# A change to a kernel

A Trainium2 kernel in raw Bass. Each change is traced through the code before it is run; then its result is given, and at the end why.

## The inputs

From the reference program:

~~~python
D_MODEL = 1024
BATCH = 1
SEQ = 512
DEPTH = 2
DEC_BATCH = 1
DEC_SEQ = 64
PAST_LEN = 256
CHUNK = 64
Q_BLOCK = 128
N_HEADS = 8
Q_LORA = 256
KV_LORA = 128
NOPE_DIM = 64
ROPE_DIM = 32
V_DIM = 64
QK_DIM = NOPE_DIM + ROPE_DIM
ATTN_W = N_HEADS * V_DIM
POOL_W = D_MODEL - ATTN_W
POOL_WINDOWS = (2, 4, 8, 16)
POOL_GROUPS = len(POOL_WINDOWS)
POOL_GC = POOL_W // POOL_GROUPS
POOL_HIST = max(POOL_WINDOWS) - 1
IN_W = Q_LORA + KV_LORA + ROPE_DIM + POOL_W
MIX_W = ATTN_W + POOL_W
D_FF = 128 * ((8 * D_MODEL // 3 + 127) // 128)
N_EXPERTS = 8
TOP_K = 2
D_EXPERT = D_FF // 2
N_DENSE = (DEPTH + 1) // 2
N_MOE = DEPTH // 2
ROPE_THETA = 10000.0
EPS = 1e-6
ATTN_SCALE = QK_DIM ** -0.5
NEG_INF = -1e30
kernel_name = 'hymba_mla_pool_stream_step'
~~~

The reference program's inputs, by name, type and shape:

~~~text
x_prompt: float32 [1, 512, 1024]
x_sample: float32 [1, 64, 1024]
c_prompt: float32 [1, 1024]
c_sample: float32 [1, 1024]
cache_ckv: float32 [2, 1, 256, 128]
cache_krope: float32 [2, 1, 256, 32]
state_pool: float32 [2, 1, 15, 512]
g_mix: float32 [2, 1024]
g_ffn: float32 [2, 1024]
w_ada: float32 [2, 1024, 6144]
b_ada: float32 [2, 6144]
w_in: float32 [2, 1024, 928]
g_q_lat: float32 [2, 256]
g_kv_lat: float32 [2, 128]
w_uq: float32 [2, 256, 768]
w_ukv: float32 [2, 128, 1024]
g_qn_nope: float32 [2, 64]
g_qn_rope: float32 [2, 32]
g_kn_nope: float32 [2, 64]
g_kn_rope: float32 [2, 32]
w_pool: float32 [2, 4, 128, 128]
pool_scale: float32 [2, 512]
w_out: float32 [2, 1024, 1024]
w_ffn_gate: float32 [1, 1024, 2816]
w_ffn_up: float32 [1, 1024, 2816]
w_ffn_down: float32 [1, 2816, 1024]
w_router: float32 [1, 1024, 8]
b_router: float32 [1, 8]
w_exp_gate: float32 [1, 8, 1024, 1408]
w_exp_up: float32 [1, 8, 1024, 1408]
w_exp_down: float32 [1, 8, 1408, 1024]
~~~

## The kernel

This version passes the check below. Parts that the changes do not touch are left out, as marked.

~~~python
import math
from contextlib import ExitStack
import concourse.bass as bass
from concourse import mybir
ALU = mybir.AluOpType
ACT = mybir.ActivationFunctionType
F32 = mybir.dt.float32
U32 = mybir.dt.uint32
F32R = mybir.dt.float32r
AX = mybir.AxisListType
P = 128
D = 1024
KD = D // P
T_P, T_S = 512, 64
T = T_P + T_S
HALF = T // 2
DEPTH = 2
# ... lines 18 to 21 left out
NOPE, ROPE, VD = 64, 32, 64
# ... lines 23 to 31 left out
GRP_T = 3
# ... lines 33 to 35 left out
MOE_SLOTS = 6
MOE_SLOT = 2048
# ... lines 38 to 46 left out
TILES = [(t * P, min(P, T - t * P)) for t in range((T + P - 1) // P)]
KEYS = T_P + PAST + T_S
KTILES = [(t * P, min(P, KEYS - t * P)) for t in range((KEYS + P - 1) // P)]
NT, NKT = len(TILES), len(KTILES)
EXT = HIST + T_P + HIST + T_S
S_AT = HIST + T_P
SLOTS = 5
SLOT = 2 * KF * P
# ... lines 55 to 114 left out
def build(nc, d, o):
    with ExitStack() as ctx:
        def sb(name, shape, dt=F32):
            return ctx.enter_context(nc.sbuf_tensor(name, shape, dt))
        def sem(name):
            return ctx.enter_context(nc.semaphore(name))
        PS = ctx.enter_context(nc.psum_tensor("PS", [P, 8, 512], F32))
        big = sb("big", [P, SLOTS * SLOT + KD * T])
# ... lines 123 to 130 left out
        mod = sb("mod", [P, DEPTH, 48, 2])
        amod = sb("amod", [P, DEPTH, 2, KD, 2])
        ident = sb("ident", [P, P])
# ... lines 134 to 142 left out
        cs, ptab, glat, pscale, iota8, before, econst, tok_id, iota, grow, br = [packed(name) for name, _ in PACK[:-1]]
# ... lines 144 to 149 left out
        tw = sb("tw", [P, NT, 4])
# ... lines 151 to 157 left out
        slot_tok = sb("slot_tok", [P, N_LIST * GRP_T], U32)
        group_tok = sb("group_tok", [P, GRP_T], U32)
        tabf = sb("tabf", [P, 16])
# ... lines 161 to 165 left out
        zeros = sb("zeros", [P, D // 8])
# ... lines 167 to 173 left out
        found0 = work[:, V_END:V_END + GRP_T * NT * P].rearrange("p (g t n) -> p g t n", g=GRP_T, t=NT)
# ... lines 175 to 197 left out
        bada = msb("bada", [P, DEPTH, 48])
# ... lines 199 to 212 left out
        dw_hi, dw_lo = dsb("dw_hi", [P, 2, D]), dsb("dw_lo", [P, 2, D])
        mid_hi, mid_lo = dsb("mid_hi", [P, KF, T]), dsb("mid_lo", [P, KF, T])
        dw3_hi, dw3_lo = [v[:, KF - 2:KF, :].rearrange("p k t -> p (k t)")[:, 0:D] for v in (mid_hi, mid_lo)]
# ... lines 216 to 218 left out
        w_hi = sb("w_hi", [P, 3, MOE_SLOT], F32R)
        w_lo = sb("w_lo", [P, 3, MOE_SLOT], F32R)
        hg_hi = sb("hg_hi", [P, KD, GRP], F32R)
        hg_lo = sb("hg_lo", [P, KD, GRP], F32R)
        mt_hi = sb("mt_hi", [P, KF, GRP], F32R)
        mt_lo = sb("mt_lo", [P, KF, GRP], F32R)
        expert_ring = big[:, 0:MOE_SLOTS * MOE_SLOT].rearrange("p (s n) -> p s n", s=MOE_SLOTS)
        rest = big[:, MOE_SLOTS * MOE_SLOT:]
        mg = rest[:, 0:GRP_T * D].rearrange("p (b t n) -> p b t n", b=2, t=GRP_T)
# ... lines 228 to 236 stand in the diff
        past_in = sem("past_in")
        out_sem = sem("stored")
        slot_full = [sem(f"slot_full{i}") for i in range(SLOTS)]
        expert_full = [sem(f"expert_full{i}") for i in range(MOE_SLOTS)]
        setup = sem("setup")
        gains_set = sem("gains_set")
        silu_c = sem("silu_c")
        ada_done, row_done, modT_done, mod_done, amod_done = sem("ada_done"), sem("row_done"), sem("modT_done"), sem("mod_done"), sem("amod_done")
        lat_in, mod_in = [sem("lat_in0"), sem("lat_in1")], sem("mod_in")
        c_in, c_cleared, wpool_in = sem("c_in"), sem("c_cleared"), sem("wpool_in")
        tab_done = sem("tab_done")
        squared, ssum_done, ms_done, rms_done, hn_done = sem("squared"), sem("ssum_done"), sem("ms_done"), sem("rms_done"), sem("hn_done")
        rinv_done, rb_done = sem("rinv_done"), sem("rb_done")
        h_prompt, h_sample = sem("h_prompt"), sem("h_sample")
        z_done, z_stat, zn_done, lat_T, lat_done = sem("z_done"), sem("z_stat"), sem("zn_done"), sem("lat_T"), sem("lat_done")
        kr_done = sem("kr_done")
        u_done, u_copied, win_done, d_done, pool_done, pool_copied = (
            sem("u_done"), sem("u_copied"), sem("win_done"), sem("d_done"), sem("pool_done"), sem("pool_copied"))
        qk_done, qk_sq, qk_sum, qk_rms, qk_norm, krc_done, qk_T, qk_copied = (
            sem("qk_done"), sem("qk_sq"), sem("qk_sum"), sem("qk_rms"), sem("qk_norm"), sem("krc_done"), sem("qk_T"), sem("qk_copied"))
        v_copied = sem("v_copied")
        s_done, max_done, exp_done, rsum_done, pT_done, pT_copied, pv_done, o_copied = (
            sem("s_done"), sem("max_done"), sem("exp_done"), sem("rsum_done"), sem("pT_done"), sem("pT_copied"), sem("pv_done"), sem("o_copied"))
        mask_in = sem("mask_in")
        y_done, x_done = sem("y_done"), sem("x_done")
        silu_done, mid_done, acc_done = (
            sem("silu_done"), sem("mid_done"), sem("acc_done"))
        h_split_hi, h_split_lo, dw_split_hi, dw_split_lo, mid_split_hi, mid_split_lo, dense_unit = (
            sem("h_split_hi"), sem("h_split_lo"), sem("dw_split_hi"), sem("dw_split_lo"), sem("mid_split_hi"), sem("mid_split_lo"),
            sem("dense_unit"))
        lg_done, top_done, tw_done, picked_done, rank_done, pos_done, tab_ready = (
            sem("lg_done"), sem("top_done"), sem("tw_done"), sem("picked_done"), sem("rank_done"), sem("pos_done"), sem("tab_ready"))
        rows_T, rows_copied, rows_stored, scattered, list_in = (
            sem("rows_T"), sem("rows_copied"), sem("rows_stored"), sem("scattered"), sem("list_in"))
        wr_in, lg_copied, found0_done, list0_done, tok0_done = (
            sem("wr_in"), sem("lg_copied"), sem("found0_done"), sem("list0_done"), sem("tok0_done"))
        zero_set, y_cleared, first_in = sem("zero_set"), sem("y_cleared"), [sem(f"first_in{t}") for t in range(GRP_T)]
        gathered, gtok_done, g_T, g_hi, g_lo = sem("gathered"), sem("gtok_done"), sem("g_T"), sem("g_hi"), sem("g_lo")
        hi_done, lo_done, unit_done = sem("hi_done"), sem("lo_done"), sem("unit_done")
# ... lines 276 to 281 stand in the diff
        y_dst = nc.dram_tensor("y_slots", ((N_LIST - 1) * GRP, D), F32, kind="Internal").ap()
        list_dst = nc.dram_tensor("slot_list", (N_LIST * GRP, 1), U32, kind="Internal").ap()
        def dense_buffers(g):
            return (dw3_hi, dw3_lo) if g == 2 else (dw_hi[:, g % 2, :], dw_lo[:, g % 2, :])
        def dense_half(u):
            if u < 2 * KF:
                return u // 2, u % 2 * D, D
# ... lines 289 to 297 left out
        class Chain:
            def __init__(self, eng, s):
                self.eng, self.s, self.n = eng, s, 0
            def step(self, ins):
                ins.then_inc(self.s, 1)
                self.n += 1
# ... lines 304 to 306 left out
        def _(sp):
# ... lines 308 to 326 left out
            def fill_ada(n):
                fill("ada", n, d["ada"][n // ADA_PARTS, n % ADA_PARTS], 2 * D)
            def fill_projections(l):
# ... lines 330 to 332 left out
                fill("u0", l, d["w_u"][l, 0], 2 * D)
                fill("u1", l, d["w_u"][l, 1], 2 * D)
# ... lines 335 to 346 left out
            sp.dma_start(ident[:], d["ident"]).then_inc(c_in, 16)
# ... lines 348 to 366 left out
            for n in range(2 * ADA_PARTS + 2, ADA_JOBS * ADA_PARTS):
# ... lines 368 to 370 left out
                if n == FIRST_A + 4:
                    store_caches(0)
                    fill("o0", 0, d["w_o"][0, 0], 2 * D)
            for j in range(1, 4):
                fill(f"o{j}", 0, d["w_o"][0, j], 2 * D)
            for e in range(N_DENSE_PARTS):
                for c in range(EXP_N):
                    fill("dense", e * EXP_N + c, d["w_gu"][e, c] if c < KF else d["w_dn"][e, c - KF], 2 * D if c < KF else SLOT)
# ... lines 379 to 390 left out
            for j in range(4):
                fill(f"o{j}", 1, d["w_o"][1, j], 2 * D)
            sp.wait_ge(zero_set, 2)
            sp.dma_start(y_dst.rearrange("(p g) (h n) -> p (g h) n", p=P, h=8),
                         zeros[:].unsqueeze(1).to_broadcast([P, 8 * (N_LIST - 1) * GRP_T, D // 8])).then_inc(y_cleared, 16)
# ... lines 396 to 406 left out
            for u in range(MOE_SLOTS):
                if u == 4:
                    for t, (at, n) in enumerate(TILES):
# ... lines 410 to 412 left out
                    sp.wait_ge(first_in[GRP_T - 1], 16)
                for s_ in range(u * MOE_SLOT // SLOT, ((u + 1) * MOE_SLOT - 1) // SLOT + 1):
# ... lines 415 to 426 left out
            for j in range(MAX_OVER):
                with sp.If(n_over > j):
                    e = sp.value_load(tab[0:1, 10 + j:11 + j], min_val=0, max_val=N_EXP - 1)
                    for u in range(UNITS_G):
                        expert_unit(e, u, (N_EXP + j) * UNITS_G + u - MOE_SLOTS + 1)
            for u in range(2):
# ... lines 433 to 438 stand in the diff
        def _(pe):
            def have(kind, n):
                pe.wait_ge(slot_full[SLOT_OF[kind, n]], 16 * FILL_OF[kind, n])
                return SLOT_OF[kind, n]
            def keep_clock(bank, count):
                for _ in range(count):
                    pe.matmul(PS[:, bank, 0:P], ident[:], ident[:], start=True, stop=True)
            def rms_sum(n):
# ... lines 447 to 449 left out
                if n == 2:
                    pe.wait_ge(acc_done, KD * N_DENSE_PARTS - 2)
                    keep_clock(0, 10)
                elif n:
                    pe.wait_ge(x_done, KD * (n // 2) + KD - 2)
                    keep_clock(4, 10)
# ... lines 456 to 459 left out
                if n:
                    keep_clock(0 if n == 2 else 4, 2)
            def rms_spread(n):
                pe.wait_ge(rinv_done, n + 1)
                for t in range(NORM_N):
                    at = t % 3 * NORM_T
                    mm = pe.matmul(PS[:, RMS_BANK[n] + t // 3, at:at + NORM_T], rms[:, 1, t:t + 1].to_broadcast([NORM_T, P]), ident[0:NORM_T, 0:NORM_T],
                                   start=True, stop=True)
                mm.then_inc(rb_done, 1)
                if n:
                    keep_clock(0 if n == 2 else 4, 6)
            def ada_turn(job):
                pe.wait_ge(row_done, job + 1)
                for b in range(2):
                    mm = pe.transpose(PS[:, 7, (2 + b) * P:(3 + b) * P], modrow[:, b * P:(b + 1) * P], ident[:])
                mm.then_inc(modT_done, 1)
            def ada_chunk(n):
# ... lines 477 to 480 left out
                for q in range(2):
                    k = 2 * part + q
                    for j in range(4):
                        at = q * D + j * ADA_W
# ... lines 485 to 494 left out
            def mixer(l):
                def latents(t):
                    at, n = TILES[t]
# ... lines 498 to 513 left out
                def latents_turn(t):
                    at, n = TILES[t]
# ... lines 516 to 713 left out
            def turn_rows():
# ... lines 715 to 732 left out
                for k in range(KD):
                    pe.wait_ge(h_prompt, KD * (2 * DEPTH - 1) + k + 1)
                    pe.wait_ge(h_sample, KD * (2 * DEPTH - 1) + k + 1)
# ... lines 736 to 752 left out
                for g in range(GRP_T):
                    list_tile(g)
                pe.wait_ge(rows_copied, NT)
                keep_clock(4, 24)
            def turn_first(t):
# ... lines 758 to 760 left out
                for k in range(KD):
                    mm = pe.matmul(PS[:, FIRST_BANK[t] + k // 4, (k % 4) * P:(k % 4 + 1) * P], hg[:, t, k * P:(k + 1) * P], ident[:],
                                   start=True, stop=True)
                mm.then_inc(g_T, 1)
            def turn_group(i, t):
                pe.wait_ge(gathered, i * 16 * GRP_T)
                pe.wait_ge(g_lo, i * GRP_T + t)
                for k in range(KD):
                    mm = pe.transpose(PS[:, 6 + k // 4, (k % 4) * P:(k % 4 + 1) * P], hg[:, t, k * P:(k + 1) * P], ident[:])
                mm.then_inc(g_T, 1)
            def group(i):
                n = pe.value_load(tab[0:1, bass.ds(i, 1)], min_val=1, max_val=GRP_T)
                def turn_pair(t, q):
                    for f in range(2 * q, min(2 * q + 2, KF)):
                        c, b = f // 4, f % 4
                        mm = pe.transpose(PS[:, 6 + f % 2, t * P:(t + 1) * P], mg[:, c % 2, t, b * P:(b + 1) * P], ident[:])
                    return mm
                for u, (w, c, j) in enumerate(EXPERT_UNITS):
                    if u in PAIR_AT:
                        q = PAIR_AT[u]
                        pe.wait_ge(gmid, i * 3 + q // 2 + 1)
                        pe.wait_ge(*((m_lo, i * N_TURNS + q) if q else (g_lo, (i + 1) * GRP_T)))
# ... lines 783 to 789 left out
                    if u == 2:
                        pe.wait_ge(g_lo, (i + 1) * GRP_T)
# ... lines 792 to 802 left out
                    def body(t):
                        if u == 0:
                            pe.wait_ge(g_lo, i * GRP_T + t + 1)
# ... lines 806 to 809 left out
                        for q in range(rows):
# ... lines 811 to 813 left out
                            for r, (x_, w_) in enumerate(((hi, W_hi), (hi, W_lo), (lo, W_hi))):
                                mm = pe.matmul(PS[:, first_bank + t, 0:cols], x_, w_, start=(k == 0 and r == 0), stop=(k == last and r == 2))
                        return mm
                    for t in range(GRP_T - 1, 0, -1):
# ... lines 818 to 820 left out
            def experts():
                turn_rows()
                for t in range(GRP_T):
                    turn_first(t)
                pe.wait_ge(tab_ready, 1)
                for q in range(N_EXP):
                    group(q)
                n_over = pe.value_load(tab[0:1, 12:13], min_val=0, max_val=MAX_OVER)
# ... lines 829 to 845 stand in the diff
            for n in range(2 * ADA_PARTS):
                if n == 2 * ADA_PARTS - 2:
                    rms_sum(0)
                if n == 2 * ADA_PARTS - 1:
                    rms_spread(0)
                ada_chunk(n)
                if n % ADA_PARTS == ADA_PARTS - 1:
                    ada_turn(n // ADA_PARTS)
            keep_clock(2, 8)
            for l in range(DEPTH):
# ... lines 856 to 866 left out
        def _(act):
# ... lines 868 to 886 left out
            def split_out(l, part):
# ... lines 888 to 895 left out
                at = (m % 2) * D + (1 - a) * 4 * P
# ... lines 897 to 914 left out
            def norm_root(n):
                act.wait_ge(ms_done, n + 1)
                act.activation(rms[:, 0, :], PS[0:NORM_T, RMS_BANK[n], 0:NORM_N], ACT.Sqrt, bias=eps[0:NORM_T, :], scale=1.0 / D).then_inc(rms_done, 1)
            def norm(n):
# ... lines 919 to 925 left out
                for k in range(KD):
                    act.wait_ge(hn_done, KD * n + k + 1)
                    act.activation(hT[:, k, 0:T_P], hT[:, k, 0:T_P], ACT.Identity, bias=mod[:, l, 24 * which + k, 0:1],
                                   scale=amod[:, l, which, k, 0:1]).then_inc(h_prompt, 1)
# ... lines 930 to 945 left out
            def mixer(l):
                for t, (at, n) in enumerate(TILES):
# ... lines 948 to 951 left out
                    for j, (c0, w) in enumerate(((0, Q_LORA), (Q_LORA, KV_LORA), (Q_LORA + KV_LORA, ROPE))):
                        chain.step(act.activation(sq[0:n, b, c0:c0 + w], PS[0:n, b, c0:c0 + w], ACT.Square,
                                                  scale=float(w) ** -0.5, accum_out=stat[0:n, b, j:j + 1]))
# ... lines 955 to 973 left out
                for j in range(QKT):
# ... lines 975 to 987 left out
                    act.activation(rst[0:n, j % 2, 8:16], stat[0:n, j % 2, 8:16], ACT.Sqrt, bias=eps[0:n, :],
                                   scale=1.0 / ROPE).then_inc(qk_rms, 1)
# ... lines 990 to 996 left out
                def pool_groups(i):
                    b, h = i // 2, i % 2
                    act.wait_ge(pool_done, 2 * POOL_G * l + i + 1)
                    act.activation(o_hi[:, 4 + b, h * HALF:(h + 1) * HALF], PS[:, POOL_BANK[i % 4], 0:HALF], ACT.Copy,
                                   scale=pscale[:, l, b:b + 1]).then_inc(pool_copied, 1)
# ... lines 1002 to 1027 left out
            def latents_out(l, t):
# ... lines 1029 to 1035 left out
                act.activation(ckvT[:, kat:kat + n], PS[:, 2 + t % 2, 2 * P:2 * P + n], ACT.Copy, scale=glat[:, l, 2:3]).then_inc(lat_done, 1)
            def heads_out(l, j):
                at, n = TILES[j] if j < NT else KTILES[j - NT]
                dst = (qT if j < NT else kT)[0:QK, :, at:at + n]
                for h in range(2):
                    act.wait_ge(qk_T, 2 * (QKT * l + j) + h + 1)
                    src = PS[0:QK, 4 + (2 * j + h) % 2, :].rearrange("p (b t) -> p b t", b=4)[:, :, 0:n]
                    act.activation(dst[:, 4 * h:4 * h + 4, :], src, ACT.Copy,
                                   scale=g96[:, l, (0 if j < NT else 1):(1 if j < NT else 2)]).then_inc(qk_copied, 1)
# ... lines 1045 to 1074 left out
            def turned_group(i, t, bank=6):
                act.wait_ge(g_T, i * GRP_T + t + 1)
                act.copy(hg_hi[:, :, t * P:(t + 1) * P], PS[:, bank:bank + 2, :].rearrange("p b (k t) -> p (b k) t", k=4)).then_inc(g_hi, 1)
            def group(i):
                n = act.value_load(tab[0:1, bass.ds(i, 1)], min_val=1, max_val=GRP_T)
                def wide(op, s, *after):
                    with act.If(n > 1):
                        for a in after:
                            act.wait_ge(*a)
                        op(GRP_T).then_inc(s, 1)
# ... lines 1085 to 1111 left out
            def experts():
                act.wait_ge(lg_done, 1)
                act.copy(rstd[0:N_EXP, 0:HALF], PS[0:N_EXP, 0, 0:HALF]).then_inc(lg_copied, 1)
                for t, (at, n) in enumerate(TILES):
# ... lines 1116 to 1119 left out
                act.activation(tw[:, :, 1:2], tw[:, :, 0:1], ACT.Exp).then_inc(top_done, 1)
                act.wait_ge(out_sem, 16 * 6 * DEPTH)
                act.wait_ge(y_done, KD * DEPTH)
                for u in range(2):
                    split_unit(0, u)
                for t in range(GRP_T):
                    turned_group(0, t, FIRST_BANK[t])
                act.wait_ge(tab_ready, 1)
                for q in range(N_EXP):
                    group(q)
                n_over = act.value_load(tab[0:1, 12:13], min_val=0, max_val=MAX_OVER)
# ... lines 1131 to 1136 stand in the diff
            act.wait_ge(setup, 1)
            squares(0)
            ada_rows(0)
            norm_root(0)
            ada_rows(1)
            for l in range(DEPTH):
# ... lines 1143 to 1150 left out
        def _(dve):
            chain = Chain(dve, dve_chain)
            def sum_squares(n, m):
                if m:
# ... lines 1155 to 1157 left out
                    dve.tensor_tensor(rstd[:], rstd[:], sqx[:, m % 2, :], ALU.add).then_inc(ssum_done, 1)
            def sum_squares_dense(e, m):
                if m:
# ... lines 1161 to 1163 left out
                    dve.tensor_tensor(rstd_d, rstd_d, sqx_d[:, m % 2, :], ALU.add).then_inc(ssum_done, 1)
# ... lines 1165 to 1174 left out
            def norm(n):
# ... lines 1176 to 1178 left out
                for k in range(KD):
                    dve.tensor_tensor(hT[:, k, :].rearrange("p (h t) -> p h t", h=2), x[:, k, :].rearrange("p (h t) -> p h t", h=2),
                                      PS[:, RMS_BANK[n]:RMS_BANK[n] + 2, 0:HALF], ALU.mult).then_inc(hn_done, 1)
# ... lines 1182 to 1188 left out
            def modulation(job):
                l, v = job // 6, job % 6
                dve.wait_ge(modT_done, job + 1)
                dve.tensor_tensor(mod[:, l, 8 * v:8 * v + 8, :].rearrange("p (j b) c -> p j b c", b=2),
                                  PS[:, 7, 2 * P:4 * P].rearrange("p (b j x) -> p j b x", b=2, j=4)[:, :, :, 0:2],
                                  bada[:, l, 8 * v:8 * v + 8].rearrange("p (j b) -> p j b", b=2).unsqueeze(3).to_broadcast([P, 4, 2, 2]),
                                  ALU.add).then_inc(mod_done, 1)
                if v % 3 == 1:
                    dve.wait_ge(mod_done, job + 1)
                    dve.scalar_tensor_tensor(out=amod[:, l, v // 3], in0=mod[:, l, 8 * v:8 * v + 8, :], scalar=1.0,
                                             in1=gmix[:, l, v // 3, :].unsqueeze(2).to_broadcast([P, KD, 2]),
                                             op0=ALU.add, op1=ALU.mult).then_inc(amod_done, 1)
# ... lines 1201 to 1205 left out
            def add_gated(bank, l, m, gate, last_sem):
                for h, c0, c1, a, cond in ((0, 0, HALF, 0, 0), (1, 0, T_P - HALF, HALF, 0), (1, T_P - HALF, HALF, T_P, 1)):
                    w = x[:, m, a:a + c1 - c0]
                    ins = dve.scalar_tensor_tensor(out=w, in0=PS[:, bank + h, c0:c1], scalar=mod[:, l, gate + m, cond:cond + 1],
                                                   in1=w, op0=ALU.mult, op1=ALU.add)
                ins.then_inc(last_sem, 1)
# ... lines 1212 to 1221 left out
            def mixer(l):
                for t, (at, n) in enumerate(TILES):
# ... lines 1224 to 1230 left out
                    dve.tensor_scalar(tok[0:n, b, Q_LORA:Q_LORA + KV_LORA], PS[0:n, b, Q_LORA:Q_LORA + KV_LORA], rst[0:n, b, 1:2],
                                      None, ALU.mult).then_inc(zn_done, 1)
# ... lines 1233 to 1242 left out
                def pool_diff(b):
# ... lines 1244 to 1250 left out
                    dve.scalar_tensor_tensor(out=dT[:, b, T_P:T], in0=s[:, S_AT + HIST:EXT], scalar=1.0 / w, in1=uE[:, b, S_AT + HIST:EXT],
                                             op0=ALU.mult, op1=ALU.subtract).then_inc(d_done, 1)
                for j in range(QKT):
# ... lines 1254 to 1258 left out
                    if j < NT:
                        heads = sq[0:n, b, :].rearrange("p (h c) -> p h c", h=NH)
                        chain.step(dve.tensor_reduce(stat[0:n, b, 0:8], heads[:, :, 0:NOPE], AX.X, ALU.add))
                        dve.tensor_reduce(stat[0:n, b, 8:16], heads[:, :, NOPE:QK], AX.X, ALU.add).then_inc(qk_sum, 1)
                    else:
                        heads = sq[0:n, b, 0:512].rearrange("p (h c) -> p h c", h=NH)
                        chain.step(dve.memset(stat[0:n, b, 8:16], 1.0))
                        dve.tensor_reduce(stat[0:n, b, 0:8], heads, AX.X, ALU.add).then_inc(qk_sum, 1)
# ... lines 1267 to 1279 left out
                    else:
                        r = rst[0:n, b, 0:8].unsqueeze(2).to_broadcast([n, NH, NOPE])
                        dve.tensor_tensor(rows[:, :, 0:NOPE], PS[0:n, b0, :].rearrange("p (h c) -> p h c", h=NH), r,
                                          ALU.mult).then_inc(qk_norm, 1)
# ... lines 1284 to 1316 left out
                def outputs_scale(i):
# ... lines 1318 to 1322 left out
                    dve.tensor_tensor(hT[:, 0:4, at:at + n], PS[:, O_BANK[i % 2], :].rearrange("p (b t) -> p b t", b=4)[:, :, 0:n],
                                      wide[:, :, 0:n], ALU.mult).then_inc(o_copied, 1)
# ... lines 1325 to 1330 left out
                def pool_lo(i):
# ... lines 1332 to 1334 left out
                    dve.scalar_tensor_tensor(out=o_lo[:, 4 + b, at], in0=PS[:, POOL_BANK[i % 4], 0:HALF], scalar=pscale[:, l, b:b + 1],
                                             in1=o_hi[:, 4 + b, at].bitcast(F32), op0=ALU.mult, op1=ALU.subtract).then_inc(o_lo_done, 1)
# ... lines 1337 to 1375 left out
            def route():
# ... lines 1377 to 1381 left out
                chain.step(dve.tensor_tensor(logit[:, 0:4, :], v[:, 0:4, :], brb, ALU.add))
                chain.step(dve.tensor_tensor(logit[0:T_S, 4, :], v[0:T_S, 4, :], br[0:T_S, :], ALU.add))
# ... lines 1384 to 1391 left out
                dve.tensor_tensor(tw[:, :, 0:1], top[:, :, 1:2], top[:, :, 0:1], ALU.subtract).then_inc(tw_done, 1)
# ... lines 1393 to 1397 left out
                chain.step(dve.tensor_tensor(picked[:, 0:NT, :], oh[:, 0], oh[:, 1], ALU.add))
# ... lines 1399 to 1403 left out
                chain.step(dve.scalar_tensor_tensor(out=place0[:], in0=rank[:, 0:NT, 0], scalar=1.0, in1=picked[:, 0:NT, 0], op0=ALU.add, op1=ALU.mult))
# ... lines 1405 to 1408 left out
                for g in range(GRP_T):
                    dve.scalar_tensor_tensor(out=found0[:, g], in0=place0[:].unsqueeze(2).to_broadcast([P, NT, P]), scalar=-float(g * P),
                                             in1=iota[:].unsqueeze(1).to_broadcast([P, NT, P]), op0=ALU.add, op1=ALU.is_equal).then_inc(found0_done, 1)
                for g in range(GRP_T):
# ... lines 1413 to 1417 left out
                big = over[:, 2, :]
                chain.step(dve.memset(over[:, 4, 0:1], 0.0))
                for e in range(1, N_EXP):
                    chain.sync()
                    chain.step(dve.tensor_tensor(over[:, 4, e:e + 1], over[:, 4, e - 1:e], big[:, e - 1:e], ALU.add))
                chain.sync()
                chain.step(dve.tensor_tensor(over[:, 5, :], over[:, 4, :], econst[:, 2, :], ALU.add))
                chain.sync()
                chain.step(dve.tensor_scalar(over[:, 5, :], over[:, 5, :], float(GRP), None, ALU.mult))
                chain.step(dve.tensor_scalar(pos_e[:, 0], rank[:, 0:NT, :], float(GRP), None, ALU.is_ge))
                chain.step(dve.tensor_tensor(pos_e[:, 1], rank[:, 0:NT, :], each(econst[:, 1, :]), ALU.add))
                chain.sync()
                chain.step(dve.tensor_tensor(pos_e[:, 0], pos_e[:, 0], each(over[:, 5, :]), ALU.mult))
                chain.sync()
                chain.step(dve.tensor_tensor(pos_e[:, 0], pos_e[:, 0], pos_e[:, 1], ALU.add))
                chain.sync()
                for k in range(2):
                    chain.step(dve.tensor_tensor(oh[:, k], oh[:, k], pos_e[:, 0], ALU.mult))
                chain.sync()
                for k in range(2):
                    chain.step(dve.tensor_reduce(pos_f[:, k, :], oh[:, k], AX.X, ALU.add))
                chain.sync()
                dve.tensor_copy(pos[:], pos_f[:]).then_inc(pos_done, 1)
                chain.step(dve.scalar_tensor_tensor(out=tabf[:, 0:N_EXP], in0=over[:, 0, :], scalar=1.0, in1=over[:, 1, :], op0=ALU.add, op1=ALU.add))
                chain.step(dve.tensor_reduce(tabf[:, 12:13], big, AX.X, ALU.add))
                for j in range(MAX_OVER):
                    chain.sync()
                    chain.step(dve.scalar_tensor_tensor(out=pos_e[:, 1, 0, :], in0=over[:, 4, :], scalar=float(j), in1=big, op0=ALU.is_equal, op1=ALU.mult))
                    chain.sync()
                    chain.step(dve.tensor_tensor(pos_e[:, 1, 1, :], pos_e[:, 1, 0, :], econst[:, 0, :], ALU.mult))
                    chain.step(dve.scalar_tensor_tensor(out=pos_e[:, 1, 2, :], in0=over[:, 3, :], scalar=1.0, in1=pos_e[:, 1, 0, :], op0=ALU.add, op1=ALU.mult))
                    chain.sync()
                    chain.step(dve.tensor_reduce(tabf[:, 10 + j:11 + j], pos_e[:, 1, 1, :], AX.X, ALU.add))
                    chain.step(dve.tensor_reduce(tabf[:, N_EXP + j:N_EXP + j + 1], pos_e[:, 1, 2, :], AX.X, ALU.add))
                chain.sync()
                chain.step(dve.tensor_scalar(tabf[:, 13:14], tabf[:, 12:13], float(N_EXP), None, ALU.add))
                chain.sync()
                dve.tensor_copy(tab[:, 0:14], tabf[:, 0:14]).then_inc(tab_ready, 1)
                dve.wait_ge(top_done, 1)
                chain.step(dve.tensor_scalar(tw[:, :, 2:3], tw[:, :, 1:2], 1.0, None, ALU.add))
# ... lines 1458 to 1464 stand in the diff
                w = UNIT_COLS[u]
                dve.tensor_tensor(w_lo[:, u % 3, 0:w], expert_ring[:, u % MOE_SLOTS, 0:w], w_hi[:, u % 3, 0:w].bitcast(F32),
                                  ALU.subtract).then_inc(lo_done, 1)
            def turned_group(i, t, bank=6):
                dve.wait_ge(g_hi, i * GRP_T + t + 1)
                dve.tensor_tensor(hg_lo[:, :, t * P:(t + 1) * P], PS[:, bank:bank + 2, :].rearrange("p b (k t) -> p (b k) t", k=4),
                                  hg_hi[:, :, t * P:(t + 1) * P].bitcast(F32), ALU.subtract).then_inc(g_lo, 1)
            def group(i):
                n = dve.value_load(tab[0:1, bass.ds(i, 1)], min_val=1, max_val=GRP_T)
                def wide(op, s, *after):
                    with dve.If(n > 1):
                        for a in after:
                            dve.wait_ge(*a)
                        op(GRP_T).then_inc(s, 1)
# ... lines 1479 to 1482 left out
                for u in range(UNITS_G):
                    if u in (4, 8, 12):
                        c = u // 4 - 1
                        part = mg[:, c % 2, :, 0:W_GU[c]]
                        wide(lambda q: dve.tensor_tensor(part[:, 0:q], part[:, 0:q], PS[:, 3:3 + q, 0:W_GU[c]], ALU.mult),
# ... lines 1488 to 1499 left out
            def experts():
# ... lines 1501 to 1503 left out
                dve.wait_ge(out_sem, 16 * 6 * DEPTH)
                dve.memset(tabf[:, 14:16], 0.0).then_inc(y_copied, 2)
                dve.wait_ge(tab_ready, 1)
                for t in range(GRP_T):
                    turned_group(0, t, FIRST_BANK[t])
                for q in range(N_EXP):
                    group(q)
                n_over = dve.value_load(tab[0:1, 12:13], min_val=0, max_val=MAX_OVER)
# ... lines 1512 to 1529 stand in the diff
                def finish(e, m):
                    dve.wait_ge(dense_unit, e * DENSE_UNITS + 2 * KF + 2 * m + 4)
                    add_gated(2 * (m % 4), l, m, 40, acc_done)
                    if m:
                        sum_squares_dense(e, m - 1)
                for e in range(N_DENSE_PARTS):
                    for u in range(DENSE_UNITS):
# ... lines 1537 to 1539 left out
                        if turned:
# ... lines 1541 to 1543 left out
                            dve.tensor_tensor(mid[:, c % 2, :].rearrange("p (h t) -> p h t", h=2), sg[:, c % 2, :].rearrange("p (h t) -> p h t", h=2),
                                              PS[:, b0 + 2:b0 + 4, 0:HALF], ALU.mult).then_inc(mid_done, 1)
# ... lines 1546 to 1569 left out
            for l in range(DEPTH):
                if l:
                    norm(2 * l)
                if l == 0:
# ... lines 1574 to 1576 left out
                    dve.tensor_scalar(g96[:, :, 0], g96[:, :, 0], SCALE, None, ALU.mult).then_inc(gains_set, 1)
# ... lines 1578 to 1581 left out
        def _(pool):
            chain = Chain(pool, pool_chain)
            def tables(l):
# ... lines 1585 to 1587 left out
                for j, tab in enumerate((qtab, ktab)):
                    for half, lo, hi in ((0, 0, ROPE), (1, 0, hr), (1, hr, ROPE)):
                        ga, gb = (lo, hi) if half == 0 else (hr - lo, hr - lo + hr)
                        pool.tensor_tensor(tab[:, half, :, lo:hi], cs[:, half, :, lo:hi],
                                           grow[:, l, j, ga:gb].unsqueeze(1).to_broadcast([P, NT, hi - lo]), ALU.mult).then_inc(tab_done, 1)
            def norm(n):
# ... lines 1594 to 1596 left out
                for k in range(KD):
                    pool.wait_ge(hn_done, KD * n + k + 1)
                    pool.tensor_scalar(hT[:, k, T_P:T], hT[:, k, T_P:T], amod[:, l, which, k, 1:2], mod[:, l, 24 * which + k, 1:2],
                                       ALU.mult, ALU.add).then_inc(h_sample, 1)
            def windows(l):
                pool.wait_ge(setup, l + 1)
                pool.wait_ge(past_in, 64 * (l + 1))
                for b in range(POOL_G):
# ... lines 1605 to 1608 left out
                    for i in range(b + 1):
# ... lines 1610 to 1612 left out
                        chain.step(pool.tensor_tensor(dst[:, lo:EXT], src[:, lo:EXT], src[:, lo - step:EXT - step], ALU.add))
                        chain.sync()
                        src = dst
                    pool.tensor_tensor(src[:, HIST:HIST + 16], src[:, HIST:HIST + 16], ptab[:, b, :], ALU.mult).then_inc(win_done, 1)
# ... lines 1617 to 1627 left out
            for l in range(DEPTH):
# ... lines 1629 to 1637 left out
            for t in range(GRP_T):
# ... lines 1639 to 1643 left out
            for k in range(2):
                for t, (at, n) in enumerate(TILES):
                    pool.indirect_dma_start(list_dst, bass.IndirectOffsetOnAxis(pos[0:n, k, t:t + 1], 0), tok_u[0:n, t:t + 1],
                                            None).then_inc(scattered, 16)
            def gather(i):
                pool.tensor_copy(group_tok[:], slot_tok[:, bass.ds(i * GRP_T, GRP_T)]).then_inc(gtok_done, 1)
                pool.wait_ge(gtok_done, i)
                n = pool.value_load(tab[0:1, bass.ds(i - 1, 1)], min_val=1, max_val=GRP_T)
                for t in range(GRP_T):
# ... lines 1653 to 1657 left out
            with pool.Fori(0, pool.value_load(tab[0:1, 13:14], min_val=N_EXP, max_val=N_EXP + MAX_OVER)) as i:
                pool.wait_ge(g_T, (i + 1) * GRP_T)
                n = gather(i + 1)
                dst = y_dst.rearrange("(g t p) n -> g p t n", t=GRP_T, p=P)[bass.ds(i, 1)].rearrange("a p t n -> (a p) t n")
# ... lines 1662 to 1667 left out
            groups = pool.value_load(tab[0:1, 13:14], min_val=N_EXP, max_val=N_EXP + MAX_OVER)
            pool.wait_ge(y_stored, (groups + 1) * 16)
            pool.value_load(tab[0:1, bass.ds(groups - 1, 1)], min_val=1, max_val=GRP_T)
            for t, (at, n) in enumerate(TILES):
                if t >= 4:
                    pool.wait_ge(back_T, t - 3)
# ... lines 1674 to 1679 stand in the diff
    pos = np.concatenate([np.arange(T_P), PAST + np.arange(T_S), np.zeros(NT * P - T)]).astype(np.float32)
    ang = (pos[:, None] * inv[None, :]).astype(np.float32).astype(np.float64)
    c, s = np.cos(ang), np.sin(ang)
    cs = np.stack([np.concatenate([c, c], 1), np.concatenate([-s, s], 1)]).astype(np.float32)
    cs = cs.reshape(2, NT, P, ROPE).transpose(2, 0, 1, 3)
    ptab = np.ones((P, POOL_G, 16), np.float32)
# ... lines 1686 to 1690 left out
    before = (p[:, None] < p[None, :]).astype(np.float32)
# ... lines 1692 to 1695 left out
    at = 2 * np.arange(MASKS)[:, None]
# ... lines 1697 to 1700 left out
    return {"chunk_mask": mask, "before": before, "econst": econst, "tok_id": tok_id, "tok_u": tok_id.astype(np.uint32),
            "iota": np.tile(p[None, :] + 1.0, (P, 1)).astype(np.float32),
            "ident": np.eye(P, dtype=np.float32), "cs": cs, "ptab": ptab, "iota8": iota8}
def kernel(**inp):
# ... lines 1705 to 1711 left out
    w_in = a["w_in"].reshape(DEPTH, KD, P, -1)
    w_lat = w_in[..., :LAT].transpose(0, 2, 1, 3)
    w_ukv = a["w_ukv"].reshape(DEPTH, KV_LORA, NH, NOPE + VD)
    w_ukv = np.concatenate([w_ukv[..., :NOPE].reshape(DEPTH, KV_LORA, -1), w_ukv[..., NOPE:].reshape(DEPTH, KV_LORA, -1)], -1)
    w_uq = a["w_uq"].reshape(DEPTH, 2, P, NH * QK).transpose(0, 2, 1, 3).reshape(DEPTH, P, -1)
    w_pool = a["w_pool"].transpose(0, 2, 1, 3).reshape(DEPTH, P, -1)
# ... lines 1718 to 1724 left out
    def expert_chunks(g, u, dn):
        gu = [w.reshape(N_EXP, 2, 4, P, F_EXP).transpose(0, 1, 3, 2, 4) for w in (g, u)]
        dn = dn.reshape(N_EXP, KF, P, D).transpose(0, 2, 1, 3)
# ... lines 1728 to 1735 left out
    def split(w):
        return w[0].reshape(D, N_DENSE_PARTS, F_EXP).transpose(1, 0, 2)
    arrays = {
        "x": x.T.reshape(KD, P, T).transpose(1, 0, 2),
        "c": c.T.reshape(KD, P, 2).transpose(1, 0, 2),
        "ada": a["w_ada"].reshape(DEPTH, ADA_PARTS, 2, P, 6, D).transpose(0, 4, 1, 3, 2, 5).reshape(ADA_JOBS, ADA_PARTS, P, -1),
# ... lines 1742 to 1744 left out
        "krope": a["cache_krope"].reshape(DEPTH, 2, P, ROPE),
        "ckv": a["cache_ckv"][:, 0].transpose(0, 2, 1),
        "hist": a["state_pool"][:, 0].reshape(DEPTH, HIST, POOL_G, P).transpose(0, 3, 2, 1),
        "w_t0": w_lat[:, :, 0:4].reshape(DEPTH, P, -1),
        "w_t1": w_lat[:, :, 4:8].reshape(DEPTH, P, -1),
# ... lines 1750 to 1754 left out
        "w_dn": out_blocks(a["w_ffn_down"][0].reshape(N_DENSE_PARTS, F_EXP, D), 2),
# ... lines 1756 to 1760 left out
    consts.update(glat=np.concatenate([cols(a["g_q_lat"]), cols(a["g_kv_lat"])], 1).transpose(2, 0, 1), g96=g96,
                  grow=np.tile(np.stack([a["g_qn_rope"], a["g_kn_rope"]], 1)[None], (P, 1, 1, 1)),
                  pscale=cols(a["pool_scale"]).transpose(2, 0, 1), br=np.tile(a["b_router"][0][None], (P, 1)))
# ... lines 1764 to 1779 left out
~~~

## The check

Each version is built for the chip and then run in the instruction-level simulator with its race detector on. The run must end, and the outputs must be finite and agree with the reference within bounds. A version can fail by a data race, a semaphore race, a deadlock, NaN or inf, wrong values, a read of memory that it has not written, or a refusal by the build. The simulator fills memory that was never written with NaN and refuses most reads of bytes that still belong to an earlier tile.

## Change 1, to the kernel above

~~~diff
--- before.py
+++ after.py
@@ -228,9 +228,8 @@
         yg = rest[:, 0:GRP_T * D].rearrange("p (t n) -> p t n", t=GRP_T)
         hg = rest[:, GRP_T * D:2 * GRP_T * D].rearrange("p (t n) -> p t n", t=GRP_T)
         h_rows = big[:, SLOTS * SLOT - NT * D:SLOTS * SLOT].rearrange("p (t n) -> p t n", t=NT)
-        back = big[:, 2 * MOE_SLOT:2 * MOE_SLOT + 2 * NT * P + 8 * D]
-        weigh = back[:, 0:2 * NT * P].rearrange("p (t k n) -> p t k n", t=NT, k=2)
-        found = back[:, 2 * NT * P:].rearrange("p (t k n) -> p t k n", t=4, k=2)
+        found = big[:, 2 * MOE_SLOT:2 * MOE_SLOT + 8 * D].rearrange("p (t k n) -> p t k n", t=4, k=2)
+        gated = rest[:, GRP_T * D:GRP_T * D + NT * 4 * P].rearrange("p (t k n) -> p t k n", t=NT, k=4)
         ow_hi_done, ow_lo_done, oh_done, o_hi_done, o_lo_done = (
             sem("ow_hi_done"), sem("ow_lo_done"), sem("oh_done"), sem("o_hi_done"), sem("o_lo_done"))
         const_in, x_in = sem("const_in"), sem("x_in")
@@ -276,6 +275,7 @@
         gsilu, gmid, m_T, m_hi, m_lo, y_copied, y_stored = (
             sem("gsilu"), sem("gmid"), sem("m_T"), sem("m_hi"), sem("m_lo"), sem("y_copied"), sem("y_stored"))
         back_in, weighed, back_T, added = [sem(f"back_in{t}") for t in range(NT)], sem("weighed"), sem("back_T"), sem("added")
+        weights_set, combined, gate_done, half_added = sem("weights_set"), sem("combined"), sem("gate_done"), sem("half_added")
         act_chain, dve_chain, pool_chain = sem("act_chain"), sem("dve_chain"), sem("pool_chain")
         PARTS = N_DENSE_PARTS
         row_dst = nc.dram_tensor("h_rows", (T, D), F32, kind="Internal").ap()
@@ -433,6 +433,7 @@
                 expert_unit(0, u, n_over * UNITS_G + N_EXP * UNITS_G + u - MOE_SLOTS + 1)
             for t, (at, n) in enumerate(TILES):
                 sp.wait_ge(added, t + 1)
+                sp.wait_ge(half_added, t + 1)
                 sp.dma_start(o["y"][:, :, at:at + n], x[:, :, at:at + n]).then_inc(out_sem, 16)
             sp.wait_ge(out_sem, 16 * (6 * DEPTH + NT))
         @block.tensor
@@ -829,17 +830,15 @@
                 with pe.If(n_over > 0):
                     with pe.Fori(0, n_over) as q:
                         group(q + N_EXP)
-                pe.wait_ge(weighed, 1)
-                keep_clock(6, 40)
-                pe.wait_ge(weighed, 2 * NT)
+                keep_clock(6, 110)
                 for t, (at, n) in enumerate(TILES):
-                    pe.wait_ge(back_in[t], 32)
+                    pe.wait_ge(combined, t + 1)
                     if t >= 4:
                         pe.wait_ge(added, t - 3)
+                        pe.wait_ge(gate_done, t - 3)
                     for k in range(KD):
-                        for j in range(2):
-                            mm = pe.matmul(PS[:, 2 * (t % 4) + k // 4, (k % 4) * P:(k % 4) * P + n], found[0:n, t % 4, j, k * P:(k + 1) * P],
-                                           weigh[0:n, t, j, 0:n], start=(j == 0), stop=(j == 1))
+                        mm = pe.transpose(PS[:, 2 * (t % 4) + k // 4, (k % 4) * P:(k % 4) * P + n], found[0:n, t % 4, 1, k * P:(k + 1) * P],
+                                          ident[0:n, 0:n])
                     mm.then_inc(back_T, 1)
             pe.wait_ge(silu_c, 1)
             pe.wait_ge(c_in, 32)
@@ -1131,6 +1130,27 @@
                 with act.If(n_over > 0):
                     with act.Fori(0, n_over) as q:
                         group(q + N_EXP)
+                def weigh_first(t):
+                    n = TILES[t][1]
+                    act.wait_ge(back_in[t], 32)
+                    act.activation(found[0:n, t % 4, 0, :], found[0:n, t % 4, 0, :], ACT.Copy, scale=tw[0:n, t, 3:4]).then_inc(weighed, 1)
+                def gate_half(t):
+                    n = TILES[t][1]
+                    cond = 0 if t < 4 else 1
+                    act.wait_ge(back_T, t + 1)
+                    for k in range(4):
+                        ins = act.activation(gated[:, t, k, 0:n], PS[:, 2 * (t % 4) + 1, k * P:k * P + n], ACT.Copy,
+                                             scale=mod[:, DEPTH - 1, 44 + k, cond:cond + 1])
+                    ins.then_inc(gate_done, 1)
+                act.wait_ge(weights_set, 1)
+                weigh_first(0)
+                for t in range(1, NT):
+                    if t < 4:
+                        weigh_first(t)
+                    gate_half(t - 1)
+                    if t == 4:
+                        weigh_first(t)
+                gate_half(NT - 1)
             act.wait_ge(c_in, 32)
             act.wait_ge(c_cleared, 1)
             act.activation(scT[:, :, 0:2], cT[:], ACT.Silu).then_inc(silu_c, 1)
@@ -1458,7 +1478,7 @@
                 chain.sync()
                 chain.step(dve.reciprocal(tw[:, :, 3:4], tw[:, :, 2:3]))
                 chain.sync()
-                chain.step(dve.tensor_tensor(tw[:, :, 2:3], tw[:, :, 1:2], tw[:, :, 3:4], ALU.mult))
+                dve.tensor_tensor(tw[:, :, 2:3], tw[:, :, 1:2], tw[:, :, 3:4], ALU.mult).then_inc(weights_set, 1)
             def split_unit(i, u):
                 i, u = i + u // UNITS_G, u % UNITS_G
                 dve.wait_ge(hi_done, i * UNITS_G + u + 1)
@@ -1512,18 +1532,25 @@
                 with dve.If(n_over > 0):
                     with dve.Fori(0, n_over) as q:
                         group(q + N_EXP)
-                for t, (at, n) in enumerate(TILES):
-                    for j in range(2):
-                        dve.tensor_scalar(weigh[0:n, t, j, 0:n], ident[0:n, 0:n], tw[0:n, t, 3 - j:4 - j], None, ALU.mult).then_inc(weighed, 1)
+                combine(0)
                 for t in range(NT):
+                    if t + 1 < 4:
+                        combine(t + 1)
                     add_back(t)
+                    if t + 1 == 4:
+                        combine(t + 1)
+            def combine(t):
+                n = TILES[t][1]
+                dve.wait_ge(weighed, t + 1)
+                dve.scalar_tensor_tensor(out=found[0:n, t % 4, 1, :], in0=found[0:n, t % 4, 1, :], scalar=tw[0:n, t, 2:3],
+                                         in1=found[0:n, t % 4, 0, :], op0=ALU.mult, op1=ALU.add).then_inc(combined, 1)
             def add_back(t):
                 at, n = TILES[t]
                 dve.wait_ge(back_T, t + 1)
                 cond = 0 if t < 4 else 1
-                for k in range(KD):
+                for k in range(4):
                     w = x[:, k, at:at + n]
-                    ins = dve.scalar_tensor_tensor(out=w, in0=PS[:, 2 * (t % 4) + k // 4, (k % 4) * P:(k % 4) * P + n],
+                    ins = dve.scalar_tensor_tensor(out=w, in0=PS[:, 2 * (t % 4), k * P:k * P + n],
                                                    scalar=mod[:, DEPTH - 1, 40 + k, cond:cond + 1], in1=w, op0=ALU.mult, op1=ALU.add)
                 ins.then_inc(added, 1)
             def ffn(l):
@@ -1674,6 +1701,9 @@
                 for k in range(2):
                     pool.indirect_dma_start(found[0:n, t % 4, k, :], None, y_dst, bass.IndirectOffsetOnAxis(pos[0:n, k, t:t + 1], 0)
                                             ).then_inc(back_in[t], 16)
+            for t, (at, n) in enumerate(TILES):
+                pool.wait_ge(gate_done, t + 1)
+                pool.tensor_tensor(x[:, 4:8, at:at + n], x[:, 4:8, at:at + n], gated[:, t, :, 0:n], ALU.add).then_inc(half_added, 1)
 def constants():
     import numpy as np
     inv = (1.0 / (10000.0 ** (np.arange(0, ROPE, 2, dtype=np.float32) / np.float32(ROPE)))).astype(np.float32)
~~~

### Trace

1. The diff, hunk by hunk.
- Views: `back` and `weigh` go. `found` starts at `big[2*MOE_SLOT]` = 4096, 8192 long. New `gated` lies in `rest[3072:5632]`.
- Semaphores: new `weights_set`, `combined`, `gate_done`, `half_added`.
- SP: each store of `x` also waits on `half_added`.
- PE: waits on `weighed` and `back_in` are replaced by `combined` and `gate_done`. The matmul pairs become one transpose per k, banks `2*(t%4)` and `+1`.
- ACT: `weigh_first` scales `found[..,0,:]` in place. `gate_half` reads the odd bank into `gated`.
- DVE: the last write of `tw` increments `weights_set` in place of a chain step.
- DVE: `combine` writes `found[..,1,:]`. `add_back` shrinks to k 0..3, even bank.
- POOL: adds `gated` into `x[:, 4:8]`.

2. Addresses. T = 576 gives NT = 5, with n = 128, 128, 128, 128, 64. `expert_ring` is `big[0:12288]` and `rest` starts at 12288. `found` now spans 4096 to 12288, ring slots 2 to 5; before it spanned 5376 to 13568. Only `big[4096:5376]`, in slot 2, is newly written by the gathers. SP's trailing `for u in range(2)` units go, if the left-out `expert_unit` indexes the ring as `split_unit` does, to slots 0 and 1, below 4096. The gathers follow `pool.wait_ge(y_stored, (groups + 1) * 16)`, which comes after the last group's output. The old `found` already covered `5376:6144` of slot 2 and slots 3 to 5 under that wait. The lines linking ring reads to `y_stored` are left out.

3. `gated` holds 5*4*128 = 2560 elements inside `hg` (`rest[3072:6144]`); it also overlaps the second half of `mg` if that view keeps its shape. Can a pending access to `hg` meet ACT's write? POOL's loop runs `n = gather(i + 1)` on every trip, so the last trip, i = groups-1, may gather a spare group into `hg`. The body of `gather` (1653 to 1657) is left out. The printed waiter is `pe.wait_ge(gathered, i * 16 * GRP_T)` in `turn_group`, whose call site is left out too. If group i calls `turn_group(i+1, t)`, PE has waited for all gathers and read `hg` before the new transposes. `gate_half(t)` waits `back_T >= t+1`, incremented on a later PE instruction, and the Trainium skill, "PSUM — Partial Sum Buffer", states that matmuls start and complete in program order. That orders PE's reads of `hg` before the write. The trailing split units, and `y_dst` having `N_LIST - 1` groups to the list's `N_LIST`, show the pipeline running ahead into the next group, but the ordering of the last gather's completion cannot be confirmed from printed lines.

4. Cycle check for tiles 0 to 3. ACT order: W0, W1, G0, W2, G1, W3, G2, G3, W4, G4. DVE order: C0, C1, A0, C2, A1, C3, A2, A3, C4, A4. PE T(t) needs `combined >= t+1`. W0 needs `back_in[0] >= 32`, C0 needs `weighed >= 1`, T0 follows, then G0 and A0 need `back_T >= 1`. C2 needs W2, which follows G0, which needs T0 only. C3 needs W3 after G1 and T1. No wait points forward to its own engine's later work.

5. Tile 4. POOL's gather waits `back_T >= 1`. W4 waits `back_in[4] >= 32`, C4 `weighed >= 5`, T4 `combined >= 5`, `added >= 1`, `gate_done >= 1`; A0 and G0 come long before. POOL's adds come after all gathers and need `gate_done` 1 to 5. Final counts of `weighed`, `combined`, `back_T`, `gate_done`, `added` and `half_added` are each 5, matching the largest waits. Each has one incrementing engine and `back_in` is one per tile, so no wait is ambiguous.

6. Reuse of `found` slot 0 by tile 4. Its accessors after tile 0's gathers, for which W0 waits, are W0, C0 and T0. W0 precedes C0 through `weighed`, C0 precedes T0 through `combined`, T0 precedes the gather through `back_T >= 1`. The half `found[..,0,0,:]` read by C0 is covered by the same chain.

7. `tw`. ACT reads `tw[.., 3:4]` after `weights_set >= 1`; the reciprocal that writes it is closed by `chain.sync()` ahead of the incrementing multiply. `combine` reads `tw[.., 2:3]` as a pointer scalar on the same engine as its writer, and waits `weighed`, which ACT raises only after `weights_set`. The removed `chain.step` lowers the increments and `self.n` together. A later `chain.sync()` no longer covers that multiply, but both readers are ordered as shown.

8. PSUM. Tile t: DVE reads bank `2*(t%4)`, ACT bank `2*(t%4)+1`, so they never share a bank. T4 overwrites banks 0 and 1 after `added >= 1` and `gate_done >= 1`. Each increment sits on the last of four instructions on queues the skill calls strict FIFO, and the four touch disjoint columns. What did the removed `pe.wait_ge(weighed, 1)` guard? It placed `keep_clock(6, ..)` after DVE's group work; the old increment also sat behind no ACT wait. Now `keep_clock(6, 110)` writes `PS[:, 6, 0:P]` straight after PE's last group. Bank 6 is read by ACT and DVE for `turn_pair` (`m_hi`, `m_lo`) and `turned_group` (`g_hi`, `g_lo`).

9. For `turn_pair`, the last down units consume `mt_hi` and `mt_lo`, so PE must have waited on the last `m_lo` before its final matmuls, in left-out lines. For `turn_group(i+1, t)`, the wait `g_lo >= (i+1)*GRP_T + t` covers tile t-1 only; the last tile's readers are waited for at the next use of bank 6. The q = 0 pair waits `(g_lo, (i + 1) * GRP_T)`, which counts tiles of groups 0 to i, that is the current group only. So the turns of group i+1 cannot be covered by a printed wait inside group i: their `g_lo` values run to `(i+2)*3`, and the printed waits for them stand in group i+1 (`u == 0`, `u == 2`, q = 0). Since `hg_hi` is single and feeds the gate and up units, the turn of the next group falls after those units. If it falls before a later pair, the wait `m_lo` with q > 0 orders it only through DVE program order. If it falls after the last pair, nothing printed orders the read of tile 2 against `keep_clock`. A later PE wait on a DVE semaphore inside the down units could close it. The call site is left out, so this stays an open suspicion.

10. Values and operands. The old sum was `found0*tw3 + found1*tw2`; W and C give the same. Bank `+1` holds k = 4..7, scaled by `mod[.., 40+k]`, added to `x[:, 4:8]`. `gated[:, t, :, 0:n]` is written on all 128 partitions before POOL reads it. POOL touches SBUF only. The transpose has input `[n, 128]`, identity `[n, n]`, fp32 output `[128, n]`. T0 to T3 start only after `combined`, which DVE raises after its group work. SP waits for both halves.

11. Weighing. No deadlock, shape or value fault appears. Two possible races remain on left-out lines: the spare gather into `hg` against `gated`, and `keep_clock(6, 110)` against the last bank 6 readers, which lost its DVE wait. The second is the riskiest new access; the PE waits on `m_lo` ahead of the last down units would close it if the next group's turn precedes them in DVE order. The printed lines prove no fault, so the forecast is a pass, with a data race as the main alternative.

Verdict before the run: it passes the check (chance of passing: 62 in 100).

### Result

The version failed with a data race.

~~~text
PsumBankConflict: PSUM bank conflict (core 0): PE WRITE(PS) and the earlier Activation READ(PS) both use PSUM bank 6, partitions 0-31, and nothing orders them: the earlier instruction is Activation instruction #849 and engine PE is only synchronized with Activation instructions through #846.
Prior Instruction I-18251 : ACT TensorCopy wait:S[g_T]>=27 out=[dt.float32r@hg_hi_set+256:[[3072, 128], [384, 8], [1, 128]]] in=[dt.float32@PS_set+3072:[[4096, 128], [1, 1024]]]  update:S[g_hi]++1
Current Instruction I-15465 :  PE Matmult out=[dt.float32@PS_set+3072:[[4096, 128], [1, 128]]] in=[dt.float32@ident_set:[[128, 128], [1, 128]], dt.float32@ident_set:[[128, 128], [1, 128]]] start_tensor_calc=True stop_tensor_calc=True tile_size=(128, 128) tile_position=(0, 0) 
~~~

## Trying a fix

Step 9's suspicion: `keep_clock(6, 110)` is the PE write. ACT #849 waits for `g_T` >= 27 = 8*3 + 2 + 1, so it is `turned_group(8, 2)`, the spare group's last tile. PE, synchronized through #846, needs the final `g_lo` count before that write.

~~~diff
--- before.py
+++ after.py
@@ -831,4 +831,5 @@
                     with pe.Fori(0, n_over) as q:
                         group(q + N_EXP)
+                pe.wait_ge(g_lo, (n_over + N_EXP + 1) * GRP_T)
                 keep_clock(6, 110)
                 for t, (at, n) in enumerate(TILES):
~~~

`g_lo` counts three tiles per group plus the spare one: 27 without overflow groups. DVE raises each count after reading bank 6 and after waiting for ACT's `g_hi`, so both readers precede the write. ACT and DVE reach that count before any back-gather work, so no cycle forms. The remaining risk is a count that left-out lines change, or a later fault, such as one on `gated` or `found`, that this race hid. Chance of passing: 85 in 100.

The patched version passed the check.

The run confirms that waiting for the final `g_lo` count, before `keep_clock(6, 110)`, removes the race and that no later fault was hidden; the patched version was not run on a chip. It cures the fault, giving up only overlap between the clock-keeping matmuls and the last turned tiles. The forecast's "each count after reading bank 6" is too broad: for the first three counts, `turned_group(0, t, FIRST_BANK[t])` reads banks that start at `FIRST_BANK[t]`, whose values are left out. The count of 27 in the message fits a run without overflow groups; the longer count with them rests on the left-out call sites. Placing `keep_clock` behind `combined` would order it too, but it would then start only after tile 0's gathers.

## Why change 1 failed

The rule is in the Trainium skill, "PSUM — Partial Sum Buffer": two engines on one bank and quadrant at once raise `PSUM_COLLISION`, status 1004. Before the change, `pe.wait_ge(weighed, 1)` stood in front of `keep_clock(6, 40)`. DVE raised it after its groups, whose `turned_group` waits for ACT's `g_hi`. A chip is exposed if the accesses overlap, even though the spare group's data is likely unused.

The trace in hindsight. Step 9 reached the pair, then left it open because "A later PE wait on a DVE semaphore inside the down units could close it". Step 11 forecast a pass on that unseen line. The printed code favoured the race: the diff deletes the wait in front of `keep_clock` and adds none. Every printed `g_lo` wait inside `group(7)` stops at 24, and that of `turn_group(8, 2)` at 26, below the 27 needed.

Step 8's "the old increment also sat behind no ACT wait" is false: DVE's `turned_group` waits on `g_hi`, so `weighed` ordered ACT's copy transitively.

Step 3's remark that `gated` overlaps the second half of `mg` is false: `mg` is `rest[0:3072]` and `gated` starts at 3072. Step 3 also suspected the spare gather into `hg` against `gated`. The patched version keeps those lines and passed. The message shows that the spare group is turned, so `turn_group`'s wait on `gathered` precedes `back_T`.

To carry over. When a change removes or renames the wait in front of clock-keeping matmuls, list the last ACT and DVE reads and writes of their PSUM bank, including the look-ahead work of a pipeline's final trip, and require a semaphore chain from those accesses to PE. Count that chain's wait values to the last tile.
